# A change to a kernel

A Trainium2 kernel in raw Bass. Each change is traced through the code before it is run; then its result is given, and at the end why.

## The inputs

From the reference program:

~~~python
D_MODEL = 2048
BATCH = 1
SEQ = 256
DEPTH = 1
DEC_BATCH = 8
DEC_SEQ = 1
PAST_LEN = 2048
PAGE_SIZE = 128
HEAD_DIM = 128
HEADS_PER_GROUP = 4
ATT_GROUPS = ((128, 1), (512, 4), (2048, 16))
N_ATT_GROUPS = len(ATT_GROUPS)
N_ATT_HEADS = N_ATT_GROUPS * HEADS_PER_GROUP
ATT_WIDTH = N_ATT_HEADS * HEAD_DIM
ATT_OUT_WIDTH = HEADS_PER_GROUP * HEAD_DIM
ATT_SCALE = HEAD_DIM ** -0.5
ROPE_THETA = 10000.0
QBLOCK = 128
SSM_WIDTH = D_MODEL // 2
SSM_GROUP = 16
SSM_GROUPS = SSM_WIDTH // SSM_GROUP
SSM_STATE = 64
D_FF = ((8 * D_MODEL // 3 + 127) // 128) * 128
IN_WIDTH = 3 * ATT_WIDTH + SSM_WIDTH + 2 * D_MODEL
RMS_EPS = 1e-6
kernel_name = "dilated_attn_s5_gated_macaron_step"
~~~

The reference program's inputs, by name, type and shape:

~~~text
x_prompt: float32 [1, 256, 2048]
x_sample: float32 [8, 1, 2048]
cache_kv_w128: float32 [1, 8, 2, 128, 4, 128]
cache_kv_w512: float32 [1, 8, 2, 512, 4, 128]
cache_kv_w2048: float32 [1, 8, 2, 2048, 4, 128]
state_ssm_re: float32 [1, 8, 64, 64]
state_ssm_im: float32 [1, 8, 64, 64]
ffn1_norm: float32 [1, 2048]
ffn1_w_gate: float32 [1, 2048, 5504]
ffn1_w_up: float32 [1, 2048, 5504]
ffn1_w_down: float32 [1, 5504, 2048]
mix_norm: float32 [1, 2048]
w_in: float32 [1, 2048, 9728]
q_norm: float32 [1, 12, 128]
k_norm: float32 [1, 12, 128]
ssm_lambda_re: float32 [1, 64, 64]
ssm_lambda_im: float32 [1, 64, 64]
ssm_log_dt: float32 [1, 64]
ssm_b_re: float32 [1, 64, 64, 16]
ssm_b_im: float32 [1, 64, 64, 16]
ssm_c_re: float32 [1, 64, 16, 64]
ssm_c_im: float32 [1, 64, 16, 64]
ssm_d: float32 [1, 1024]
glu_w: float32 [1, 1024, 1024]
glu_b: float32 [1, 1024]
w_attn_branch: float32 [1, 512, 2048]
w_ssm_branch: float32 [1, 1024, 2048]
w_out: float32 [1, 2048, 2048]
ffn2_norm: float32 [1, 2048]
ffn2_w_gate: float32 [1, 2048, 5504]
ffn2_w_up: float32 [1, 2048, 5504]
ffn2_w_down: float32 [1, 5504, 2048]
~~~

## The kernel

This version passes the check below. Parts that the changes do not touch are left out, as marked.

~~~python
import numpy as np
import concourse.bass as bass
from concourse import mybir
D = 2048
P = 128
KD = D // P
NT = 256
NS = 8
T = NT + NS
FF = 5504
HD = 128
NSLOT = 4
# ... lines 13 to 16 left out
SW = 1024
SC = SW // P
NTILE = 32
STEP = 4
NB = NT // STEP
LAGS = STEP + 1
# ... lines 23 to 43 left out
VEC_LOADS = (("ffn1_norm", 0, 16), ("mix_norm", 16, 16), ("ffn2_norm", 32, 16), ("q_norm", 48, 12),
             ("k_norm", 60, 12), ("glu_b", 72, 8))
V_NORM, V_HEAD, V_GLU, NV = (0, 16, 32), 48, 72, 80
# ... lines 47 to 53 stand in the diff
    past = 2048
    pos = np.concatenate([np.arange(NT), np.full(NS, past)]).astype(np.float32)
    inv = np.power(np.float32(10000.0), -np.arange(HD // 2, dtype=np.float32) * np.float32(2.0 / HD))
# ... lines 57 to 60 left out
    for first, width, base in ((0, P, C_MASK0), (P, NT, C_MASK1)):
# ... lines 62 to 66 left out
class Phase:
    def __init__(self, name, iters, slabs, groups, slab0, group0):
        self.name, self.iters, self.slabs, self.groups = name, iters, slabs, groups
# ... lines 70 to 78 left out
    for name, iters, slabs, groups in ORDER:
# ... lines 80 to 88 left out
def loop(eng, ph, body, peel=0, tail=0):
# ... lines 90 to 105 left out
def build_layer(nc, A, O):
# ... lines 107 to 111 left out
    def region(nbytes):
        at = top[0]
# ... lines 114 to 116 left out
    def tile(name, shape, dt=f32, at=None):
        if at is None:
            at = region(4 * int(np.prod(shape[1:])))
# ... lines 120 to 127 left out
    CH = 4 * KD * T
# ... lines 129 to 137 left out
    RX = region(CH)
    x_t = tile("x_t", [P, KD, T], f32, RX)
    u4, att_v, qb1 = tiles(RX, CH, ("u4", [P, NTILE, NS + NB + NS]),
# ... lines 141 to 167 left out
    QKV = 4 * (2 * NH * T + 2 * NH * HD)
    RM = region(QKV)
    qk, v_tok = tiles(RM, QKV, ("qk", [P, 2 * NH, T]),
                      ("v_tok", [P, 2, NH * HD]))
    tab0, tab1, z_out, d_tmp, z_in, xs, p_tmp, sv = tiles(
        RM, QKV, ("tab0", [P, TB]), ("tab1", [P, TB]), ("z_out", [P, 2, 4 * NB]), ("d_tmp", [P, 2, 4 * NB]), ("z_in", [P, 2, 4 * NB]),
        ("xs", [P, 2, 4, NS + 1 + NB]), ("p_tmp", [P, 2, 4 * NB]), ("sv", [P, 2, 4 * NB]))
    tab = [tab0, tab1]
    zs_hi, zs_lo = tiles(RM, QKV, ("zs_hi", [P, SC, T], f32r), ("zs_lo", [P, SC, T], f32r))
    YT = RM + 31008
    RR = region(4 * (SC * T + 2 * T + 2 * 512 + 512))
    RRN = top[0] - RR
    u_t, cs, k_rows, s_rows = tiles(RR, RRN, ("u_t", [P, SC, T]), ("cs", [P, 2, T]), ("k_rows", [P, 2, 512]), ("s_rows", [P, 512]))
    ku = [tile(f"ku{k}", [P, NSLOT * HD], f32, RR + 2048 * k) for k in range(4)]
    RV = RR + RRN - 6 * 2048
    vu = [tile(f"vu{k}", [P, NSLOT * HD], f32, RV + 2048 * k) for k in range(6)]
    yt_v, ys_v = tiles(YT, RV - YT, ("yt_v", [P, SC, NT]), ("ys_v", [P, SC, NS]))
    xnew, xtmp, st_rows = tiles(RV, 6 * 2048, ("xnew", [P, 2, 256]), ("xtmp", [P, 3, 256]), ("st_rows", [P, 6, P]))
    em_tab, ctmp, b_in, c_in = tiles(RM, top[0] - RM, ("em_tab", [P, 3, NTILE, NB]),
                                           ("ctmp", [P, 2, NTILE, NB // 2]), ("b_in", [P, 2, NTILE, 16]),
                                           ("c_in", [P, 2, SC, 64]))
    prm, pw, npowi, wf, scr = tiles(RM + 40960, top[0] - RM - 40960, ("prm", [P, 4 * NTILE]), ("pw", [P, 2, NTILE, LAGS]),
                                   ("npowi", [P, NTILE, LAGS]), ("wf", [P, 2, NTILE, STEP]), ("scr", [P, 26, NTILE]))
    vec_rows, prm_rows, log_dt, x0_rows = tiles(RM, 4096, ("vec_rows", [P, P]), ("prm_rows", [P, P]), ("log_dt", [P, 2]),
# ... lines 192 to 198 stand in the diff
    s_new = tile("s_new", [P, 2, NTILE, NS])
    x_fin = tile("x_fin", [P, 2, NTILE])
# ... lines 201 to 209 left out
    pb = nc.alloc_psum_tensor("pb", [P, 4, 512], f32)
    ssm_tab = nc.dram_tensor("ssm_tab", [SC, P, TB], f32).ap()
# ... lines 212 to 214 left out
    y_dram = nc.dram_tensor("y_dram", [2, SC, P // 2, 4 * (NS + NB)], f32).ap()
# ... lines 216 to 242 left out
    vs_ready, v_step, v_sum_ready, pv_done, pv_read = sems("vs_ready v_step v_sum_ready pv_done pv_read")
# ... lines 244 to 246 left out
    xs_zero, su_done, sv_ready, zr_ready, zi_step, zr_step, scan_ready, xi_ready, xr_ready, y_done, y_read = sems(
        "xs_zero su_done sv_ready zr_ready zi_step zr_step scan_ready xi_ready xr_ready y_done y_read")
    y_stored, yt_loaded, yl_loaded, gelu_ready, zhi_ready, zlo_ready, sgl_ready, shi_ready, slo_ready = sems(
# ... lines 250 to 254 left out
    def q_end(name):
        return PH[name].slab0 + PH[name].iters * PH[name].slabs
# ... lines 257 to 267 left out
    prompt_kv = [O["kv128_p"][0, 0], O["kv512_p"][0, 0], O["kv2048_p"][0, 0]]
    UNIT_LOAD, UNIT_USE = 17, 13
# ... lines 270 to 275 stand in the diff
        return ap.rearrange("p n (j i) -> p n i j", i=2)
    def in_order(ap):
        return ap.rearrange("p (i j) -> p j i", i=2)
    H0, H1 = slice(0, NT // 2), slice(NT // 2, T // 2)
    block = nc.Block()
    with block:
        @block.sync
        def _(sync):
            n_stored = [0]
            def put(ph, i, j, src, kt=KS, mt=256):
# ... lines 286 to 291 left out
                src = src.rearrange("(k p) m -> p k m", p=P)
                if below(n, 1):
                    sync.dma_start(dst[:, 0:2], src[:, 0:2]).then_inc(half_loaded, 16)
                    sync.dma_start(dst[:, 2:4], src[:, 2:4]).then_inc(slab_loaded[slot], 16)
                    return
                sync.dma_start(dst, src).then_inc(slab_loaded[slot], 16)
            def cols(w, row, rows, col, width=256):
                return w[row:row + rows, bass.ds(col, width)]
            def shift(g, row, rows, times=1):
                src = caches[g][:, :, bass.ds(row + 1, rows)].rearrange("b t n h d -> (b t) n (h d)")
                dst = new_caches[g][:, :, bass.ds(row, rows)].rearrange("b t n h d -> (b t) n (h d)")
                sync.dma_start(dst, src).then_inc(stored, 16)
# ... lines 304 to 349 left out
            for name, col0 in (("u", UOFF), ("q", 0), ("k", NH * HD), ("v", 2 * NH * HD), ("gates_a", GOFF)):
                ph = PH[name]
                for i in range(ph.iters):
                    for j in range(4):
# ... lines 354 to 362 left out
                        if q_slab == 0:
                            sync.wait_ge(slab_used, q_end("down02"))
                            sync.dma_start(masks[:], A["consts"][:, C_MASK0:NC]).then_inc(const_loaded, 16)
                            sync.wait_ge(tab_stored, 16 * 3 * SC)
                            sync.wait_ge(e_stored, 16 * SC)
                            sync.dma_start(cs[:].rearrange("p a t -> p (a t)"), A["consts"][:, 0:2 * T]).then_inc(const_loaded, 16)
                        if 8 <= q_slab < 32:
# ... lines 370 to 373 left out
                            jj = n % 4
                            s, col, part = (n // 4, NS, n // 4) if n < 16 else (0, 0, STEP) if n < 20 else (STEP - 1, NS + NB, STEP)
                            width = NB if n < 16 else NS
                            for g in range(2):
                                row, at = 32 * jj + 16 * g, 64 * (jj % 2) + 16 * s
                                sync.dma_start(u4[at:at + 16, 2 * (jj // 2) + g::4, col:col + width],
                                               u_t[row:row + 16, :, part * NB:part * NB + width]).then_inc(u4_loaded, 16)
                        if 0 <= v_slab - UNIT_LOAD < len(UNITS):
# ... lines 382 to 390 left out
                            src = caches[g][b, 0].rearrange("(m r) h d -> m r (h d)", r=dil)[:, 0, :]
                            sync.dma_start(ku[n % 4][:], src).then_inc(ku_loaded[n % 4], 16)
# ... lines 393 to 397 left out
            def store_y(k):
                sync.wait_ge(y_read, k + 1)
                for p in range(2):
                    sync.dma_start(y_dram[p, bass.ds(k, 1)].rearrange("o r (a c) -> (o r) a c", a=4),
                                   u4[64 * p:64 * p + 64, bass.ds(4 * k, 4), 0:NS + NB]).then_inc(y_stored, 16)
            def load_y(half, m):
# ... lines 404 to 411 stand in the diff
                    put(ph, i, j, cols(w_in, 512 * (j % 4), 512, GOFF + D + i * 512 + 256 * (j // 4)))
                    if j in (1, 5):
# ... lines 414 to 426 left out
                        for g, (_, dil) in enumerate(GROUPS):
                            src = caches[g].rearrange("b t (m r) h d -> b t m r (h d)", r=dil)[bass.ds(2 * i + h, 1), 1, :, 0, :]
                            sync.dma_start(vu[3 * h + g][:], src.rearrange("o m c -> (o m) c")).then_inc(vu_loaded[h], 16)
                    if j in (3, 7):
# ... lines 431 to 434 left out
                        else:
                            sync.wait_ge(y_done, 2 * i + h - 1)
                        src = ssm_tab[bass.ds(2 * i + h, 1)].rearrange("o p c -> (o p) c")
                        sync.dma_start(tab[h][:], src).then_inc(tab_loaded[h], 16)
# ... lines 439 to 466 left out
            for c0, c1, n in ((0, 8 * P, 4), (8 * P, 14 * P, 7), (14 * P, 15 * P, 8)):
                sync.wait_ge(yrow_ready, n)
                sync.dma_start(O["y_p"][0].rearrange("(b p) d -> p b d", p=P)[:, :, c0:c1], y_rows[:, 0:2, c0:c1]).then_inc(stored, 16)
# ... lines 470 to 473 left out
        def _(act):
# ... lines 475 to 524 left out
            def store_table(i, j):
                def row(i, c0, c1):
# ... lines 527 to 538 left out
            def ffn(f):
                names = [f"up{f}0", f"down{f}0", f"up{f}1", f"down{f}1", f"up{f}2", f"single{f}", f"down{f}2"]
                for nm in names:
# ... lines 542 to 554 left out
                    half = ph.slabs // 2
                    def up(i):
                        h, tile0 = HID0[nm] + i, 10 if w == 1 else 2 * i
                        for j in range(ph.slabs):
# ... lines 559 to 577 left out
                            if nm == "up01" and j == 4:
# ... lines 579 to 583 left out
                                for g in range(2):
                                    at = slice(64 * g, 64 * g + 64)
# ... lines 586 to 588 left out
                            if j == ph.slabs - 1:
                                act.wait_ge(hid_ready, h + 1)
                                act.activation(halves(act_hi[:, bass.ds(tile0, w), :]), by_parity(hid_v[:, 0:w]), ACT.Copy).then_inc(acthi_ready, 1)
# ... lines 592 to 611 left out
            def head_rows(x, j):
                for e in turned_pairs(x):
                    if j == turned_at(e):
                        c0 = 256 * (e % 2)
                        act.wait_ge(heads_t, e - 5)
                        rows = pb[:, 2, :].rearrange("p (a b) -> p a b", a=2)
                        if e >= 12:
                            act.activation(v_tok[:, :, 256 * (e - 12):256 * (e - 11)], rows, ACT.Copy).then_inc(rows_ready, 1)
# ... lines 620 to 623 left out
                        act.activation(k_rows[:, t0:2, c0:c0 + 256], rows[:, t0:2], ACT.Copy).then_inc(rows_ready, 1)
# ... lines 625 to 631 left out
                if (x, j) == (14, 1):
                    act.wait_ge(samples_t, 1)
                    act.activation(s_rows[0:SAMPLES, 0:2 * HD], pb[0:SAMPLES, 3, 0:2 * HD], ACT.Copy).then_inc(samples_ready, 1)
                if (x, j) == (18, 2):
                    act.wait_ge(samples_t, 2)
                    act.activation(s_rows[0:SAMPLES, 2 * HD:3 * HD], pb[0:SAMPLES, 3, 0:HD], ACT.Copy).then_inc(samples_ready, 1)
            def attention(i, j):
# ... lines 639 to 643 left out
                if i % 2 == 0 and j == 3:
                    act.wait_ge(inv_sum, h + 1)
                    act.activation(probs[:, 0:NG * P], probs[:, 0:NG * P], ACT.Copy, scale=stat[:, 6:7])
                    act.activation(probs[:, NG * P:], probs[:, NG * P:], ACT.Copy, scale=stat[:, 7:8]).then_inc(pn_ready, 1)
                if i % 2 == 1 and j == 1:
                    act.wait_ge(p_t, h + 1)
                    act.activation(probs_t[:, 0:8], pb[:, 0:2, :].rearrange("p a (b c) -> p (a b) c", b=4), ACT.Copy)
                    act.activation(probs_t[:, 8], pb[:, 2, 0:P], ACT.Copy).then_inc(pt_ready, 1)
                if i % 2 == 1 and j == 3:
                    act.wait_ge(att_done, h + 1)
                    act.activation(att_v[:, h, 0:NT], pb[:, 3, 0:NT], ACT.Copy).then_inc(att_read, 1)
                if i == 7 and j == 0:
                    act.wait_ge(att_read, 3)
                    act.wait_ge(sc_ready, len(UNITS))
                    act.wait_ge(prod_ready, len(UNITS))
                    act.activation(halves(att_hi[:, 0:3])[:, :, :, H0], by_parity(att_v[:, 0:3, 0:NT]), ACT.Copy).then_inc(att_hi_ready, 1)
                if i == 5 and j == 0:
# ... lines 661 to 671 stand in the diff
                    if j in (0, 3):
                        h = j // 3
# ... lines 674 to 677 left out
                        for g in range(NG):
                            for hh in range(NSLOT):
# ... lines 680 to 687 stand in the diff
                        act.wait_ge(su_done, k + 1)
                        if below(i, 1) and h == 0:
                            act.wait_ge(xs_zero, 1)
                        else:
                            act.wait_ge(scan_ready, 2 * k)
                            act.wait_ge(y_done, k)
                        s_ps = pb[:, 0:2, 0:288].rearrange("p h (a r c) -> p r a h c", a=2, r=2)
                        for ri in range(2):
                            act.activation(sv[:, ri].rearrange("p (a h c) -> p a h c", a=2, h=2), s_ps[:, ri, :, :, 0:NB], ACT.Copy)
                            act.activation(s_new[:, ri, bass.ds(4 * k, 4), :].rearrange("p (a h) c -> p a h c", h=2),
                                           s_ps[:, ri, :, :, NB:NB + NS], ACT.Copy)
                        for ri in range(2):
                            ins = act.activation(xs[:, ri, :, 0:NS], x0_t[:, ri, :, bass.ds(4 * k, 4)].rearrange("p b t -> p t b"), ACT.Copy)
                        ins.then_inc(sv_ready, 1)
                    if below(i, 1) and j == 0:
                        act.wait_ge(att_read, NSLOT)
                        act.activation(halves(att_hi[:, 3:4])[:, :, :, H0], by_parity(att_v[:, 3:4, 0:NT]), ACT.Copy).then_inc(att_hi_ready, 1)
                    if isinstance(i, int) and i == ph.iters - 1 and j == 6:
                        act.wait_ge(pv_read, NS)
                        act.activation(halves(att_hi[:])[:, :, :, H1], by_parity(att_v[:, :, NT:T]), ACT.Copy).then_inc(att_hi_ready, 1)
            def sigmoid(c):
                act.activation(gates[:, bass.ds(c, 2), :], gates[:, bass.ds(c, 2), :], ACT.Sigmoid).then_inc(sig_ready, 1)
            def vec_load(k, sem):
                name, row, rows = VEC_LOADS[k]
                src = A[name][0]
                if len(src.shape) == 1:
                    src = src.rearrange("(r c) -> r c", c=P)
                act.dma_start(vec_rows[row:row + rows, :], src).then_inc(sem, 16)
            def more_loads(c):
                if c == 2:
                    act.dma_start(log_dt[64:96, :], A["ssm_log_dt"][0].rearrange("(t g) -> t g", g=2)).then_inc(dt_loaded, 16)
                    for row, name in ((0, "ssm_lambda_re"), (32, "ssm_lambda_im")):
                        act.dma_start(prm_rows[row:row + 32, :], A[name][0].rearrange("(t g) s -> t (g s)", g=2)).then_inc(par_loaded, 16)
                if c in (3, 4):
                    for t in (2 * c - 6, 2 * c - 5):
                        for g in range(2):
                            src = A["ssm_d"][0].rearrange("(k t g c) -> t g k c", k=SC, t=4, g=2)[t, g]
                            act.dma_start(prm_rows[96 + SC * g:96 + SC * g + SC, 32 * t:32 * t + 32].rearrange("k (a c) -> k a c", a=2),
                                          src[:, None, :].to_broadcast([SC, 2, 16])).then_inc(par_loaded, 16)
# ... lines 727 to 750 left out
            for name in ("u", "q", "k", "v", "gates_a"):
                ph = PH[name]
                for i in range(ph.iters):
# ... lines 754 to 765 left out
            for i in range(2):
                for g in range(4):
                    if (i, g) == (0, 0):
# ... lines 769 to 780 stand in the diff
                            act.wait_ge(yl_loaded, 16 * 8)
                            act.wait_ge(slab_used, q_end("gates_b"))
                            act.wait_ge(y_read, SC)
                        half = slice(4 * n, 4 * n + 4)
                        act.activation(zs_v[:, half, NT:T], ys_v[:, half], ACT.Gelu_apprx_tanh).then_inc(gelu_ready, 1)
                        act.activation(zs_v[:, half, 0:NT], yt_v[:, half], ACT.Gelu_apprx_tanh).then_inc(gelu_ready, 1)
                        act.wait_ge(gelu_ready, 2 * n + 2)
                        act.activation(halves(zs_hi[:, half]), by_parity(zs_v[:, half]), ACT.Copy).then_inc(zhi_ready, 1)
            def glu(i, ph=PH["glu"]):
                for j in range(4):
                    split_hi(ph, i, j + LEAD)
                    if j % 2 == 1:
# ... lines 793 to 801 left out
                        act.activation(halves(s_hi[:, 2 * c:2 * c + 2]), by_parity(up_v[:]), ACT.Copy).then_inc(shi_ready, 1)
                    if i == 1 and j == 0:
                        act.wait_ge(st_t, 1)
                        act.activation(st_rows[:, 0:4, :], pb[:, 0, :].rearrange("p (a b) -> p a b", a=4), ACT.Copy)
                        act.activation(st_rows[0:32, 4:6, :], pb[0:32, 1, 0:256].rearrange("p (a b) -> p a b", a=2),
                                       ACT.Copy).then_inc(st_rows_ready, 1)
            loop(act, PH["glu"], glu, 2)
            def merged_hi(c):
                act.wait_ge(m_ready, c + 1)
                act.activation(halves(act_hi[:, bass.ds(2 * c, 2), :]), by_parity(hid_v[:]), ACT.Copy).then_inc(acthi_ready, 1)
# ... lines 812 to 829 left out
            act.activation(ys_c[:, :, 0:KD - 1], x_t[:, 0:KD - 1, NT:T].rearrange("p k b -> p b k"), ACT.Copy).then_inc(last_moved, 1)
            act.wait_ge(yt_ready, KD // 2 + 1)
            act.activation(y_rows[:, 0:2, 15 * P:D], pb[:, 2:4, 0:P], ACT.Copy).then_inc(last_moved, 1)
# ... lines 833 to 835 left out
        def _(dve):
# ... lines 837 to 879 left out
            def residual(ph, i, g, j, scale):
# ... lines 881 to 883 left out
                dve.scalar_tensor_tensor(x_t[:, bass.ds(2 * c, 2), :], pa[:, b:b + 2, 0:T], scale,
                                         x_t[:, bass.ds(2 * c, 2), :], ALU.mult, ALU.add).then_inc(evacuated, 1)
                return c
            def ssm_table(i, j):
                if j == 5:
# ... lines 889 to 892 left out
                    def lags(k):
                        return ca_tmp[:, k].rearrange("p t (n f) -> p t n f", n=LAGS)
                    def c_of(ri):
                        return c_t[:, ri, :, None, :].to_broadcast([P, 4, LAGS, 16])
                    def pow_of(t):
                        return t[:, bass.ds(4 * i, 4), :, None].to_broadcast([P, 4, LAGS, 16])
# ... lines 899 to 903 left out
                    dve.tensor_tensor(ca5[:, :, 0, 16:], ca_tmp[:, 0], ca_tmp[:, 1], ALU.subtract).then_inc(ca_ready, 1)
            def lag_table(i):
                dve.wait_ge(k_done, i + 1)
                for g in range(2):
                    ins = dve.scalar_tensor_tensor(pb[:, 2 + g, 0:32], d_mask[:], prm[:, bass.ds(3 * NTILE + SC * g + i, 1)],
                                                   pb[:, 2 + g, 0:32], ALU.mult, ALU.add)
                ins.then_inc(k_step, 1)
                dve.wait_ge(k_step, i + 1)
# ... lines 912 to 918 stand in the diff
                dve.tensor_copy(y_rows[:, 0:2, 256 * c:256 * c + 256], pb[:, 0:2, 0:256]).then_inc(yrow_ready, 1)
            def last_residual(ph, i, g, j):
# ... lines 921 to 923 left out
                dve.scalar_tensor_tensor(x_t[:, k], pa[:, b, 0:T], 0.5, x_t[:, k], ALU.mult, ALU.add).then_inc(last_added, 1)
                k = KD - 1
                dve.wait_ge(slab_used, ph.slab(i, j)[2] + 1)
                dve.scalar_tensor_tensor(x_t[:, k, 0:NT], pa[:, b + 1, 0:NT], 0.5, x_t[:, k, 0:NT], ALU.mult, ALU.add).then_inc(last_added, 1)
                dve.scalar_tensor_tensor(ys_c[:, :, k], pa[:, b + 1, NT:T], 0.5, x_t[:, k, NT:T], ALU.mult, ALU.add).then_inc(last_added, 1)
            def ffn(f):
                for nm in [f"up{f}0", f"down{f}0", f"up{f}1", f"down{f}1", f"up{f}2", f"single{f}", f"down{f}2"]:
# ... lines 931 to 949 left out
                    half = ph.slabs // 2
                    def up(i):
                        h, a, tile0 = HID0[nm] + i, ACT0[nm] + i, 10 if w == 1 else 2 * i
                        first = nm == "up00" and below(i, 1)
                        for j in range(ph.slabs):
# ... lines 955 to 980 left out
                            if j == ph.slabs - 1:
# ... lines 982 to 986 left out
                                dve.tensor_tensor(halves(act_lo[:, bass.ds(tile0, w), :]), by_parity(hid_v[:, 0:w]),
                                                  halves(act_hi[:, bass.ds(tile0, w), :].bitcast(f32)), ALU.subtract).then_inc(actlo_ready, 1)
# ... lines 989 to 993 left out
            def u_out(ph, i):
                b = 2 * ph.banks(i, 0)
                dve.wait_ge(slab_used, ph.slab(i, 3)[2] + 1)
                if i == 0:
                    dve.wait_ge(tab_stored, 16 * 3 * SC)
                    dve.wait_ge(e_stored, 16 * SC)
# ... lines 1000 to 1017 left out
            def attention(i, j):
                h = i // 2
                if i % 2 == 0 and j == 0:
# ... lines 1021 to 1025 left out
                    dve.scalar_tensor_tensor(probs[:, n0:], pb[:, 1:3, :].rearrange("p a b -> p (a b)")[:, 0:NG * NT], SCALE,
                                             masks[:, n0:], ALU.mult, ALU.add).then_inc(sm_ready, 1)
# ... lines 1028 to 1040 left out
            def decode(i, j):
# ... lines 1042 to 1053 left out
                if (i, j) == (6, 3):
# ... lines 1055 to 1059 left out
                    dstep(dve.tensor_tensor(att_new[:, 0], att_new[:, 0], att_new[:, 1], ALU.add))
                    dve.tensor_tensor(att_new[:, 0], att_new[:, 0], att_new[:, 2], ALU.add).then_inc(dec_ready, 1)
            def add_values(k):
# ... lines 1063 to 1071 stand in the diff
                        E, M = tab[h][:, E0:M0].rearrange("p (a c) -> p a c", a=2), tab[h][:, M0:TB]
                        dve.wait_ge(sv_ready, k + 1)
                        if not (below(i, 1) and h == 0):
                            dve.wait_ge(xi_ready, k)
                        dve.tensor_tensor(d_tmp[:, 0], sv[:, 1], E[:, 0], ALU.mult).then_inc(zi_step, 1)
                        dve.tensor_tensor(d_tmp[:, 1], sv[:, 0], E[:, 1], ALU.mult).then_inc(zi_step, 1)
                        dve.wait_ge(zi_step, 5 * k + 2)
                        dve.tensor_tensor(z_in[:, 1], d_tmp[:, 0], d_tmp[:, 1], ALU.subtract).then_inc(zi_step, 1)
# ... lines 1080 to 1082 left out
                        dve.tensor_tensor_scan(z_out[:, 1], M, z_in[:, 1], 0.0, ALU.mult, ALU.add).then_inc(scan_ready, 1)
                        dve.wait_ge(zr_ready, k + 1)
                        dve.tensor_tensor_scan(z_out[:, 0], M, z_in[:, 0], 0.0, ALU.mult, ALU.add).then_inc(scan_ready, 1)
                    last = isinstance(i, int) and i == ph.iters - 1 and j == 5
                    if last:
                        add_values(NS - 1)
                    if j in (2, 5):
                        h = j // 4
                        k = 2 * i + h
                        E = tab[h][:, E0:M0].rearrange("p (a c) -> p a c", a=2)
# ... lines 1093 to 1102 left out
                        else:
                            dve.wait_ge(y_read, k)
                        dve.tensor_tensor(xs[:, 1, :, NS + 1:NS + 1 + NB], d_tmp[:, 0].rearrange("p (t c) -> p t c", t=4),
                                          d_tmp[:, 1].rearrange("p (t c) -> p t c", t=4), ALU.add).then_inc(xi_ready, 1)
# ... lines 1107 to 1111 left out
                                          halves(att_hi[:, 3:4].bitcast(f32))[:, :, :, H0], ALU.subtract).then_inc(att_lo_ready, 1)
                    if j % 4 == 3:
                        g = j // 4
# ... lines 1115 to 1120 stand in the diff
            dve.memset(ones[:], 1.0)
            dve.memset(mean_w[:], 1.0 / D).then_inc(const_ready, 1)
            dve.wait_ge(vec_t, 1)
# ... lines 1124 to 1139 left out
            for name in ("u", "q", "k", "v", "gates_a"):
                ph = PH[name]
                for i in range(ph.iters):
                    x = XQ.get(name, -99) + i
                    for j in range(4):
# ... lines 1145 to 1159 left out
                        if 0 <= n < len(UNITS):
                            g, b = UNITS[n]
                            dve.wait_ge(prod_ready, n + 1)
                            dve.tensor_reduce(sc_dec[:, g, b, :], prod[n % 2][:], AX.X, ALU.add).then_inc(sc_ready, 1)
                        if j == 3 and name == "u":
                            u_out(ph, i)
                        elif j == 3 and name == "gates_a":
                            times_rstd(gates[:, 2 * i:2 * i + 2, :], ph, i, 0, j).then_inc(evacuated, 1)
                        elif j == 3 and name == "v":
# ... lines 1169 to 1172 left out
            for i in range(2):
                for g in range(4):
                    split_lo(ph, i, g + LEAD)
                    c, b = 4 * i + g, 2 * ph.banks(i, g)
                    dve.wait_ge(slab_used, ph.slab(i, g)[2] + 1)
# ... lines 1178 to 1183 stand in the diff
                        dve.tensor_tensor(halves(zs_lo[:, half]), by_parity(zs_v[:, half]), halves(zs_hi[:, half].bitcast(f32)), ALU.subtract).then_inc(zlo_ready, 1)
            ph = PH["glu"]
# ... lines 1186 to 1197 left out
            def merged_lo(c):
                dve.wait_ge(acthi_ready, ACT0["ssm_branch"] + c + 1)
                dve.tensor_tensor(halves(act_lo[:, bass.ds(2 * c, 2), :]), by_parity(hid_v[:]), halves(act_hi[:, bass.ds(2 * c, 2), :].bitcast(f32)),
                                  ALU.subtract).then_inc(actlo_ready, 1)
            def ssm_branch(i, ph=PH["ssm_branch"]):
                for j in range(4):
# ... lines 1204 to 1206 left out
                    if j % 2 == 1:
# ... lines 1208 to 1213 left out
                        dve.tensor_tensor(up_v[:, :, 0:NT].rearrange("p u (c s) -> p u s c", s=STEP),
                                          pa[:, b:b + 2, 0:NT].rearrange("p u (s c) -> p u s c", s=STEP),
                                          sig[:, :, 0:NT].rearrange("p u (c s) -> p u s c", s=STEP), ALU.mult).then_inc(prod_s, 1)
# ... lines 1217 to 1221 left out
                        dve.tensor_tensor(hid_v[:], up_v[:], gates[:, bass.ds(2 * c, 2), :], ALU.add).then_inc(m_ready, 1)
# ... lines 1223 to 1238 left out
        def _(pe):
# ... lines 1240 to 1326 left out
            def ssm_table(i, j):
# ... lines 1328 to 1338 left out
                if j == 6:
# ... lines 1340 to 1344 left out
                    for wide, ri in ((True, 0), (False, 0), (False, 1), (True, 1)):
                        for t in range(4):
                            for g in range(2):
                                at = slice(64 * g, 64 * g + 64)
# ... lines 1349 to 1414 left out
            def heads_to_rows(x, j):
                for e in turned_pairs(x):
                    if j == turned_at(e):
# ... lines 1418 to 1425 left out
                        for u in range(2):
                            src = qk[:, 2 * e + u, :] if e < 12 else gate_v[:, u, :]
# ... lines 1428 to 1472 left out
            def decode(i, j):
# ... lines 1474 to 1483 left out
                if (i, j) == (6, 2):
                    pe.wait_ge(diag_ready, 1)
                    pe.wait_ge(att_read, 3)
                    for g in range(NG):
# ... lines 1488 to 1512 stand in the diff
                    if j % 4 == 0:
                        open_group(ph, i, j // 4)
# ... lines 1515 to 1517 left out
                    if j in (1, 4):
# ... lines 1519 to 1525 left out
                        for m in range(4):
                            for half, g in ((0, 0), (1, 1), (0, 1), (1, 0)):
                                at, c0 = slice(64 * half, 64 * half + 64), TB_B + m * P + 64 * g
                                ins = pe.matmul(pb[64 * g:64 * g + 64, half, m * (NS + NB):(m + 1) * (NS + NB)], tab[h][at, c0:c0 + 64],
                                                u4[at, bass.ds(4 * k + 2 * (m // 2) + g, 1), NS:2 * NS + NB], start=True, stop=True)
                        ins.then_inc(su_done, 1)
# ... lines 1532 to 1540 stand in the diff
                                            start=True, stop=True)
                        ins.then_inc(pv_done, 1)
            def keep_warm(n):
                for _ in range(n):
# ... lines 1545 to 1618 left out
        def _(pool):
# ... lines 1620 to 1749 left out
            pool.wait_ge(tab_stored, 16 * 3 * SC)
            pool.wait_ge(const_loaded, 32)
            def heads(x):
                for u in range(2):
# ... lines 1754 to 1762 left out
                    pool.tensor_tensor(qk[:, n], qk[:, n], silu_v[:, u], ALU.add).then_inc(qk_ready, 1)
            def store_prompt(kv, g):
                pool.wait_ge(rows_ready, 6 * kv + 2 * g + 2)
                src = v_tok[:, :, g * 512:(g + 1) * 512] if kv else k_rows
                dst = prompt_kv[g][kv].rearrange("n h d -> n (h d)")
                if g == 0:
                    pool.dma_start(dst, src[:, 1]).then_inc(rows_stored, 16)
                else:
                    pool.dma_start(dst.rearrange("(t p) c -> p t c", p=P), src if kv else src[:]).then_inc(rows_stored, 16)
# ... lines 1772 to 1796 left out
            pool.memset(xs[:, :, :, NS:NS + 1], 0.0).then_inc(xs_zero, 1)
            def gates_b(i):
                for h in range(2):
                    k = 2 * i + h
                    pool.wait_ge(vs_ready, k + 1)
                    pool.tensor_tensor(vu[3 * h][:], vu[3 * h][:], vu[3 * h + 1][:], ALU.add).then_inc(v_step, 1)
                    pool.wait_ge(v_step, k + 1)
                    pool.tensor_tensor(vu[3 * h][:], vu[3 * h][:], vu[3 * h + 2][:], ALU.add).then_inc(v_sum_ready, 1)
                    E = tab[h][:, E0:M0].rearrange("p (a c) -> p a c", a=2)
                    pool.wait_ge(sv_ready, k + 1)
                    if not (below(i, 1) and h == 0):
                        pool.wait_ge(xr_ready, k)
                    pool.tensor_tensor(p_tmp[:, 0], sv[:, 0], E[:, 0], ALU.mult).then_inc(zr_step, 1)
                    pool.wait_ge(zr_step, 4 * k + 1)
                    pool.tensor_tensor(p_tmp[:, 1], sv[:, 1], E[:, 1], ALU.mult).then_inc(zr_step, 1)
                    pool.wait_ge(zr_step, 4 * k + 2)
                    pool.tensor_tensor(z_in[:, 0], p_tmp[:, 0], p_tmp[:, 1], ALU.add).then_inc(zr_ready, 1)
# ... lines 1814 to 1818 left out
                    if not (below(i, 1) and h == 0):
                        pool.wait_ge(y_read, k)
                    pool.tensor_tensor(xs[:, 0, :, NS + 1:NS + 1 + NB], p_tmp[:, 0].rearrange("p (t c) -> p t c", t=4),
                                       p_tmp[:, 1].rearrange("p (t c) -> p t c", t=4), ALU.subtract).then_inc(xr_ready, 1)
            loop(pool, PH["gates_b"], gates_b, 1, 1)
# ... lines 1824 to 1831 stand in the diff
            tmp = [xtmp[:, k].rearrange("p (b t) -> p b t", b=NS) for k in range(2)]
            for ri, (x, y, op) in enumerate(((0, 1, ALU.subtract), (1, 0, ALU.add))):
# ... lines 1834 to 1836 left out
                step(pool.tensor_tensor(xnew[:, ri].rearrange("p (b t) -> p b t", b=NS), tmp[0],
                                        s_new[:, ri].rearrange("p t b -> p b t"), ALU.add))
            pool.wait_ge(yl_loaded, 16 * 8)
            pool.wait_ge(y_stored, 32 * SC)
# ... lines 1841 to 1868 left out
~~~

## The check

Each version is built for the chip and then run in the instruction-level simulator with its race detector on. The run must end, and the outputs must be finite and agree with the reference within bounds. A version can fail by a data race, a semaphore race, a deadlock, NaN or inf, wrong values, a read of memory that it has not written, or a refusal by the build. The simulator fills memory that was never written with NaN and refuses most reads of bytes that still belong to an earlier tile. The race detector takes semaphore waits and drains, with what follows from them, as order. Queue order serves between TensorE's matmuls and transposes, except in the row-tile case below; on another engine it does not order a compute instruction's write after an earlier compute instruction's read, whatever the distance. It also counts as data races, when nothing orders them, two engines on one PSUM bank and 32-partition quadrant, reads included; two matmuls from different row tiles of one tiling mode into one bank and quadrant; and two Pool instructions in which different Q7 cores both read or both write the same 16 partitions, the cores being counted from each operand's start partition. A wait on an engine's compute instruction covers its earlier compute instructions. Most reads of SBUF or PSUM bytes last written under another tensor's name are refused, padding included.

## Change 1, to the kernel above

~~~diff
--- before.py
+++ after.py
@@ -47,7 +47,7 @@
 C_COS, C_SIN, C_MASK0 = 0, T, 2 * T
 C_MASK1 = C_MASK0 + NG * P
 NC = C_MASK1 + NG * NT
-TB_B, TB_C, TB_K, TB_E, TB_M, TB = 0, 512, 1024, 1536, 2048, 2304
+TB_B, TB_C, TB_K, TB_E, TB_M, TB = 0, 512, 1024, 1280, 1792, 2048
 MAGIC = 1.5 * 2.0 ** 23
 TWO_PI = (6.28125, 0.0019350051879882812, 3.0199157663e-07)
 def shape_constants():
@@ -192,7 +192,7 @@
                                                 ("x0_rows", [P, 2, 2, P]))
     BASE2 = 4 * (2 * NTILE * NB + NTILE * NB + 2 * NTILE * NB // 2)
     pre, bb_t, ca5, kbig, ca_tmp, im_tmp, c_cur, c_t, b_tmp, d_mask = tiles(
-        RM, BASE2, ("pre", [P, 2, 4, STEP, 16]), ("bb_t", [P, 512]), ("ca5", [P, 4, 2, (LAGS + 1) * 16]), ("kbig", [P, 2, 2, P]),
+        RM, BASE2, ("pre", [P, 2, 4, STEP, 16]), ("bb_t", [P, 512]), ("ca5", [P, 4, 2, (LAGS + 1) * 16]), ("kbig", [P, 2, 2, 64]),
         ("ca_tmp", [P, 2, 4, LAGS * 16]), ("im_tmp", [P, 2, 4, LAGS * 16]),
         ("c_cur", [P, 2, 2, 64]), ("c_t", [P, 2, 4, 16]), ("b_tmp", [P, 2, 4, STEP, 16]), ("d_mask", [P, 32]))
     x0_t = tile("x0_t", [P, 2, NS, NTILE])
@@ -270,6 +270,7 @@
     UNITS = [(g, b) for g in range(NG) for b in range(NS)]
     E0, M0 = TB_E, TB_M
     PV = 4 * (NS + NB)
+    YD, YS, YW = P, P + 2 * (NS + NB), NS + NB
     def halves(ap):
         return ap.rearrange("p n (i j) -> p n i j", i=2)
     def by_parity(ap):
@@ -404,8 +405,8 @@
                 jj, g = m // 2, m % 2
                 if m == 0:
                     sync.wait_ge(y_stored, 128 * half + 128)
-                row, t = 32 * jj + 16 * g, 2 * (jj // 2) + g
-                src = y_dram[jj % 2, 4 * half:4 * half + 4].rearrange("k (s c) (a n) -> c (k s) a n", s=STEP, a=4)[:, :, t, NS:NS + NB]
+                row, t = 32 * jj + 16 * g, 2 * (jj % 2) + g
+                src = y_dram[jj // 2, 4 * half:4 * half + 4].rearrange("k (s c) (a n) -> c (k s) a n", s=STEP, a=4)[:, :, t, NS:NS + NB]
                 sync.dma_start(yt_v[row:row + 16, 4 * half:4 * half + 4, :].rearrange("c k (s n) -> c (k s) n", s=STEP), src).then_inc(yt_loaded, 16)
             def gates_b(i, ph=PH["gates_b"]):
                 for j in range(8):
@@ -661,11 +662,6 @@
                     act.wait_ge(dmax_ready, 1)
                     act.activation(dec_p[:], pb[0:32, 3, 0:NG * P + NG], ACT.Exp, bias=stat[0:32, 9:10], scale=SCALE,
                                    accum_out=stat[0:32, 10:11]).then_inc(dexp_ready, 1)
-            def read_y(k):
-                act.wait_ge(y_done, k + 1)
-                act.activation(u4[:, bass.ds(4 * k, 4), 0:NS + NB].rearrange("p (a g) c -> p a g c", g=2),
-                               pb[:, 2:4, P:P + 144].rearrange("p g (a c) -> p a g c", a=2), ACT.Copy)
-                act.activation(x_fin[:, :, bass.ds(4 * k, 4)], xs[:, :, :, NS + NB], ACT.Copy).then_inc(y_read, 1)
             def gates_b(i, ph=PH["gates_b"]):
                 for j in range(8):
                     split_hi(ph, i, j + LEAD)
@@ -680,8 +676,6 @@
                                 v = vu[3 * h + g][:, hh * HD:(hh + 1) * HD]
                                 ins = act.activation(v, v, ACT.Copy, scale=pt_dec[:, g, bass.ds(NSLOT * k + hh, 1)])
                         ins.then_inc(vs_ready, 1)
-                    if j == 4 or (j == 7 and not (isinstance(i, int) and i == ph.iters - 1)):
-                        read_y(2 * i + j // 5)
                     if j in (1, 4):
                         h = j // 4
                         k = 2 * i + h
@@ -769,12 +763,10 @@
                         sigmoid(0)
                         sigmoid(2)
                     split_hi(PH["attn_branch"], i, g + LEAD)
-                    if (i, g) == (0, 0):
-                        read_y(SC - 1)
-                    elif i == 0:
+                    if i == 0 and g:
                         sigmoid(4 * g)
                         sigmoid(4 * g + 2)
-                    elif g in (1, 3):
+                    if i == 1 and g in (1, 3):
                         n = g // 2
                         act.wait_ge(yt_loaded, 16 * 8 * (n + 1))
                         if n == 0:
@@ -912,7 +904,7 @@
                 for t in range(4):
                     for a in range(2):
                         at = 64 * (t % 2) + 32 * a
-                        ins = dve.tensor_copy(kbig[at:at + 32, t // 2, :, at:64 * (t % 2) + 64], pb[32 * t:32 * t + 32, 2:4, 0:64 - 32 * a])
+                        ins = dve.tensor_copy(kbig[at:at + 32, t // 2, :, 32 * a:64], pb[32 * t:32 * t + 32, 2:4, 0:64 - 32 * a])
                 ins.then_inc(kbig_ready, 1)
             def rows_back(c):
                 dve.wait_ge(yt_ready, c + 1)
@@ -1063,9 +1055,17 @@
                 dve.wait_ge(pv_done, k + 1)
                 dve.tensor_tensor(att_v[:, :, bass.ds(NT + k, 1)], pb[:, 0, PV:PV + NSLOT, None],
                                   att_new[:, 0, bass.ds(NSLOT * k, NSLOT), None], ALU.add).then_inc(pv_read, 1)
+            def read_y(k):
+                dve.wait_ge(y_done, k + 1)
+                dve.tensor_tensor(u4[:, bass.ds(4 * k, 4), 0:YW].rearrange("p (h g) c -> p h g c", g=2),
+                                  pb[:, 2:4, YD:YD + 2 * YW].rearrange("p h (g c) -> p h g c", g=2),
+                                  pb[:, 2:4, YS:YS + 2 * YW].rearrange("p g (h c) -> p h g c", h=2), ALU.add)
+                dve.tensor_copy(x_fin[:, :, bass.ds(4 * k, 4)], xs[:, :, :, NS + NB]).then_inc(y_read, 1)
             def gates_b(i, ph=PH["gates_b"]):
                 for j in range(8):
                     split_lo(ph, i, j + LEAD)
+                    if j == 4:
+                        read_y(2 * i)
                     if j in (1, 4):
                         h = j // 4
                         k = 2 * i + h
@@ -1115,6 +1115,8 @@
                         if below(i, 1) and g == 0:
                             dve.wait_ge(att_done, NSLOT)
                         times_rstd(gates[:, bass.ds(KD + 4 * i + 2 * g, 2), :], ph, i, g, j).then_inc(evacuated, 1)
+                    if j == 7 and not (isinstance(i, int) and i == ph.iters - 1):
+                        read_y(2 * i + 1)
             dve.memset(prm_rows[96:P, :], 0.0).then_inc(d_zero, 1)
             dve.memset(eps_t, EPS)
             dve.memset(head_w[:], 1.0 / HD)
@@ -1178,6 +1180,8 @@
                     dve.wait_ge(sig_ready, c + 1)
                     dve.tensor_tensor(gates[:, 2 * c:2 * c + 2, :], pa[:, b:b + 2, 0:T], gates[:, 2 * c:2 * c + 2, :],
                                       ALU.mult).then_inc(evacuated, 1)
+                    if c == 0:
+                        read_y(SC - 1)
                     if i == 1 and g in (1, 3):
                         half = slice(2 * g - 2, 2 * g + 2)
                         dve.wait_ge(zhi_ready, g // 2 + 1)
@@ -1488,25 +1492,26 @@
                         pe.transpose(pb[:, 3, g * 32:(g + 1) * 32], dec_p[:, g * P:(g + 1) * P], ident[0:32, 0:32])
                     pe.matmul(pb[:, 3, P:P + 96], ones[0:32, :], dec_diag[:].rearrange("p a b -> p (a b)"),
                               start=True, stop=True).then_inc(dt_done, 1)
+            def y_direct(k):
+                h = k % 2
+                if k:
+                    pe.wait_ge(y_read, k)
+                for g in range(2):
+                    for half, a in ((0, 0), (1, 1), (0, 1), (1, 0)):
+                        at, c0 = slice(64 * half, 64 * half + 64), TB_K + (2 * a + g) * 64
+                        pe.matmul(pb[64 * a:64 * a + 64, 2 + half, YD + g * YW:YD + (g + 1) * YW], tab[h][at, c0:c0 + 64],
+                                  u4[at, bass.ds(4 * k + 2 * a + g, 1), 0:YW], start=True, stop=True)
             def y_products(k):
                 h = k % 2
                 pe.wait_ge(xr_ready, k + 1)
                 pe.wait_ge(xi_ready, k + 1)
-                if k:
-                    pe.wait_ge(y_read, k)
-                for a in range(2):
-                    def y_out(half, g):
-                        return pb[64 * half:64 * half + 64, 2 + g, P + a * (NS + NB):P + (a + 1) * (NS + NB)]
-                    for g in range(2):
-                        c0 = TB_K + (2 * a + g) * P
-                        pe.matmul(pb[:, 2 + g, P + a * (NS + NB):P + (a + 1) * (NS + NB)], tab[h][:, c0:c0 + P],
-                                  u4[:, 4 * k + 2 * a + g, 0:NS + NB], start=True, stop=False)
+                for half in range(2):
                     for ri in range(2):
-                        for g, half in ((0, 0), (1, 1), (0, 1), (1, 0)):
+                        for g, a in ((0, 0), (1, 1), (0, 1), (1, 0)):
                             t = 2 * a + half
                             at, c0 = slice(64 * g, 64 * g + 64), TB_C + (2 * t + ri) * 64
-                            ins = pe.matmul(y_out(half, g), tab[h][at, c0:c0 + 64], xs[at, ri, t, 0:NS + NB],
-                                            start=False, stop=ri == 1)
+                            ins = pe.matmul(pb[64 * a:64 * a + 64, 2 + g, YS + half * YW:YS + (half + 1) * YW], tab[h][at, c0:c0 + 64],
+                                            xs[at, ri, t, 0:YW], start=ri == 0, stop=ri == 1)
                 ins.then_inc(y_done, 1)
             def gates_b(i, ph=PH["gates_b"]):
                 for j in range(8):
@@ -1532,9 +1537,10 @@
                     if j in (2, 5):
                         h = j // 4
                         k = 2 * i + h
-                        pe.wait_ge(v_sum_ready, k + 1)
                         if below(i, 1) and h == 0:
                             pe.wait_ge(att_read, NSLOT)
+                        y_direct(k)
+                        pe.wait_ge(v_sum_ready, k + 1)
                         pe.wait_ge(sv_ready, k + 1)
                         for hh in range(NSLOT):
                             ins = pe.matmul(pb[:, 0, PV + hh:PV + hh + 1], vu[3 * h][:, hh * HD:(hh + 1) * HD], ones[:, 0:1],
@@ -1824,8 +1830,8 @@
             pool.wait_ge(y_read, SC)
             for jj in range(4):
                 for g in range(2):
-                    row, at = 32 * jj + 16 * g, 64 * (jj % 2)
-                    pool.dma_start(ys_v[row:row + 16], u4[at:at + 16, 2 * (jj // 2) + g::4, 0:NS]).then_inc(yl_loaded, 16)
+                    row, at = 32 * jj + 16 * g, 64 * (jj // 2)
+                    pool.dma_start(ys_v[row:row + 16], u4[at:at + 16, 2 * (jj % 2) + g::4, 0:NS]).then_inc(yl_loaded, 16)
             pool.wait_ge(pv_done, NS)
             step = Chain(pool, xnew_step)
             ar, ai = (a_t[:, ri, None, :].to_broadcast([P, NS, NTILE]) for ri in range(2))
~~~

### Trace

1. The diff, hunk by hunk.
   - Constants: `TB_K, TB_E, TB_M, TB` become 1024, 1280, 1792, 2048, so the K part of a table shrinks from 512 to 256 columns.
   - `kbig` becomes [P, 2, 2, 64].
   - New names are `YD, YS, YW = P, P + 2 * (NS + NB), NS + NB`.
   - `load_y` swaps `jj // 2` and `jj % 2` between partition half and tile index.
   - ACT loses `read_y` and its three call places; the sigmoid branch conditions are rewritten.
   - `lag_table` writes `kbig` columns 32a:64.
   - DVE gains `read_y`, called at j == 4, at j == 7 and at c == 0.
   - PE gains `y_direct`; `y_products` writes new columns of `pb` banks 2 and 3.
   - PE's j in (2, 5) part calls `y_direct` before `wait_ge(v_sum_ready, k + 1)`.
   - Pool's `ys_v` loads swap the same two indices.

2. Table columns. Does K still fit its slot? `kbig` has 2·2·64 = 256 columns, and TB_E − TB_K = 256. E is 1280..1792, 512 columns as before, and M is 256. PE reads `c0 = TB_K + (2 * a + g) * 64`, width 64; the last is a=1, g=1: 1216..1280. The lines of `store_table` that copy `kbig` out are left out.

3. Placement in `kbig`. For t=3, a=1: at=96, so rows 96..127, `t // 2` = 1, both groups, columns 32..63, from `pb[96:128, 2:4, 0:32]`. The old form put them at columns 96..127 of a 128-wide block; the off-diagonal halves are dropped. `y_direct` uses only the 64×64 diagonal blocks, with rows `at` for `half`, so t = 2a + half matches. Rows 32..63 need zeros in columns 0..31; the writer of those zeros is among lines left out.

4. PSUM geometry. NB = 256/4 = 64, so YW = 72, YD = 128, YS = 272. Direct terms take 128..271 and state terms 272..415, inside 512 fp32. One 72-column output stays in one bank.

5. Do different row tiles meet in one bank and quadrant? In `y_direct` the row tile is `64 * half` and the bank is `2 + half`: bank 2 gets row tile 0 only, bank 3 row tile 64 only. In `y_products` the row tile is `64 * g` and the bank `2 + g`: the same pairing. Between the two functions it also holds. Two row tiles never share a bank here.

6. Does a `start=True` destroy a sum? By the Trainium skill's PSUM page, `first_mm` clears written-bits over the bank and quadrants, never data. The `y_direct` products are single matmuls, so clearing their bits later is harmless. In `y_products`, half 0 runs ri=0 over four (g, a) places, each its own bank and quadrants, then ri=1 adds. Half 1's start comes after half 0's sums are complete. The sums stand.

7. Index mapping. A direct term for tile 2a+g, input half `half`, lands at partitions 64a, bank 2+half, column block g. A state term lands at partitions 64a, bank 2+g, block half. `read_y` reads the first as `p h (g c) -> p h g c` and the second as `p g (h c) -> p h g c`, and writes u4 index 4k + 2h + g. So position is (partition a, index 2·half+g). `load_y` with jj = 2a + half takes `y_dram[jj // 2]` and t = `2 * (jj % 2) + g`: for jj=1, partition half 0, t=2+g. Pool's load uses the same pair. All agree.

8. Order of `y_direct`. For k=0, PE first waits `att_read` NSLOT, which covers ACT's reads of bank 3. For k=1, at j=5, `pe.wait_ge(y_read, 1)` needs DVE's `read_y(0)` at j=4, and that waits `y_done` 1. For k=2 it needs `read_y(1)`, at j=7 of trip 0. The last, `read_y(7)`, comes at c == 0 after the loop; no `y_direct(8)` exists. The place where `y_products` is called is left out, but ACT formerly read at the same j values. The printed waits form no cycle.

9. Overwrites. DVE writes `u4` after `dve.wait_ge(y_done, k + 1)`, and `y_done` on PE's last product covers its earlier `u4` reads. `store_y` waits `y_read` k+1, which sits on the later `tensor_copy` and covers the add. `x_fin` reads `xs` column NS+NB; Pool and DVE rewrite it only after `y_read` k. `tab[h]` is reloaded after `y_done`. Removing `read_y` from ACT takes away its `y_done` wait, yet `act.wait_ge(y_done, k)` remains before ACT rewrites `xs`.

10. Sigmoid branches. Old: (0,0) read only, i=0 with g=1..3 sigmoids, i=1 with g in (1,3) gelu. New `if i == 0 and g` and `if i == 1 and g in (1, 3)` give the same sets.

11. Operand legality of the new DVE add. Its output is `u4`, in SBUF. Its inputs are `pb[:, 2:4, YD:YD + 2 * YW]` and `pb[:, 2:4, YS:YS + 2 * YW]`. Is `pb` really PSUM for both? `pb = nc.alloc_psum_tensor("pb", [P, 4, 512], f32)` says so. The Trainium skill's PSUM page allows a VectorE instruction at most one tensor input from PSUM, and says the chip reads a second as zeros without an error; neither of its exceptions is a `tensor_tensor`. The neighbouring add in `add_values` takes one PSUM input beside `att_new`. So this operand pair breaks a hardware rule on every schedule, eight times over.

12. What would follow if it were let through: with the second input as zero, every y would lose its state term, and the prompt and decode outputs would be wrong by far more than rounding. The `x_fin` copy has a single SBUF input and is legal.

13. Weighing. Geometry, accumulation, mapping and semaphores hold as far as printed. The one certain fault is the two-PSUM-input `tensor_tensor` in DVE's `read_y`. It is met first when the instruction is built, so a refusal by the build is the forecast; wrong values from the missing state term come second, should no check catch it.

Verdict before the run: the build refuses it (chance of passing: 6 in 100).

### Result

The version was refused by the build.

~~~text
AssertionError: tensor_tensor: in0 and in1 cannot both be in PSUM; an instruction reads at most one non-scalar input from PSUM (copy one to SBUF first)
  line 1173, in _: loop(dve, PH["gates_b"], gates_b, 1, 1)
  line 93, in loop: body(i)
  line 1068, in gates_b: read_y(2 * i)
  line 1060, in read_y: dve.tensor_tensor(u4[:, bass.ds(4 * k, 4), 0:YW].rearrange("p (h g) c -> p h g c", g=2),
~~~

## Trying a fix

Step 11 of the trace found this fault. The message's in0 and in1 are the YD and YS views of pb in the new DVE read_y, at line 1060, first reached from read_y(2 * i) at line 1068. The direct terms need an SBUF stop and an ordered add.

~~~diff
--- before.py
+++ after.py
@@ -1058,6 +1058,9 @@
             def read_y(k):
                 dve.wait_ge(y_done, k + 1)
+                dve.tensor_copy(u4[:, bass.ds(4 * k, 4), 0:YW].rearrange("p (h g) c -> p h g c", g=2),
+                                pb[:, 2:4, YD:YD + 2 * YW].rearrange("p h (g c) -> p h g c", g=2)).then_inc(k_step, 1)
+                dve.wait_ge(k_step, SC + k + 1)
                 dve.tensor_tensor(u4[:, bass.ds(4 * k, 4), 0:YW].rearrange("p (h g) c -> p h g c", g=2),
-                                  pb[:, 2:4, YD:YD + 2 * YW].rearrange("p h (g c) -> p h g c", g=2),
+                                  u4[:, bass.ds(4 * k, 4), 0:YW].rearrange("p (h g) c -> p h g c", g=2),
                                   pb[:, 2:4, YS:YS + 2 * YW].rearrange("p g (h c) -> p h g c", h=2), ALU.add)
                 dve.tensor_copy(x_fin[:, :, bass.ds(4 * k, 4)], xs[:, :, :, NS + NB]).then_inc(y_read, 1)
~~~

Each instruction now has one PSUM input, and y_done still protects u4 from an early overwrite. No semaphore is added: lag_table raises k_step once per i, likely SC times in all and before gates_b, so SC + k + 1 counts exactly the new copy. A different total would deadlock or leave the add unordered. Left-out kbig zeroing and the store_table copy could hide a second fault. Chance of passing: 77 in 100.

The patched version passed the check.

The version passes, so the patch cures the fault: the direct terms are copied to `u4`, and the add then reads one range of `pb`. It was not run on a chip. The forecast inferred SC earlier increments of `k_step` partly from left-out lines; the pass agrees with `SC + k + 1`, but does not print the total. The patch gives up the single-instruction add, for one more DVE instruction and a wait.

## Why change 1 failed

The rule that decides the case is that a VectorE instruction may take at most one tensor input from PSUM. It is stated by the build's refusal and by the Trainium skill's page on PSUM.

Before change 1 there was no such pair. The direct and state products accumulated into one PSUM range, and ACT's `read_y` copied it out with a single PSUM input.

On a chip. The build refuses this version, so no program exists and nothing reaches a chip.

The trace in hindsight. The forecast was right, and step 11 decided it: it looked up where `pb` is allocated, counted two PSUM inputs and named the rule. The counts that it rests on hold: `read_y` runs for k = 0 to 7, and columns 128..271 and 272..415 recount correctly.

Steps 2, 3 and 8 met left-out lines: the copy out of `kbig`, the writer of its zeros, and the place that calls `y_products`. The refusal settles none of these. The patched version keeps the table layout, the 64-wide `kbig`, the index swaps and the places of `read_y` and `y_direct`, so its simulator pass supports steps 2, 3, 7 and 8, though it tests none of them alone. The values that step 12 describes were not run.

To carry over. When a PSUM sum is split into two ranges and a VectorE instruction is to add them, find the memory of each tensor input: at most one may be in PSUM, so the other part must first be copied to SBUF, and the copy must be ordered before the add, as the patch does with a semaphore wait.
